# Stick-breaking attention: tile order moved into an Order class, head-by-head order in the loop, separate order for the last pair, and a new head-packing schedule

A Trainium2 kernel in raw Bass, reviewed for correctness before it was run.

## The reference

~~~python
import math
import jax, jax.numpy as jnp
from jax import lax
import numpy as np
D_MODEL = 1024
BATCH = 1
SEQ = 1024
DEPTH = 2
CHUNK = 64
Q_BLOCK = 128
N_MIXERS = 2
BRANCH_WIDTH = D_MODEL
IN_WIDTH = 4 * BRANCH_WIDTH
SB_HEADS = 16
SB_HEAD_DIM = BRANCH_WIDTH // SB_HEADS
DIFF_HEADS = 8
DIFF_HEAD_DIM = BRANCH_WIDTH // (2 * DIFF_HEADS)
N_DIFF_LAYERS = DEPTH // N_MIXERS
ALIBI_MAX_EXP = 8.0
RMS_EPS = 1e-6
NEG_INF = -1e30
kernel_name = "hybrid_stickbreak_diffattn_adaln_trunk"
def rms_norm(x, g):
    xf = x.astype(jnp.float32)
    y = xf * lax.rsqrt(jnp.mean(xf * xf, axis=-1, keepdims=True) + RMS_EPS)
    return (y * g.astype(jnp.float32)).astype(x.dtype)
def split_query_blocks(t):
    s, e = t.shape[-2], t.shape[-1]
    t = t.reshape(t.shape[:-2] + (s // Q_BLOCK, Q_BLOCK, e))
    return jnp.moveaxis(t, -3, 0)
def merge_query_blocks(t):
    nb, b, h, q, e = t.shape
    t = jnp.moveaxis(t, 0, 2).reshape(b, h, nb * q, e)
    return t.transpose(0, 2, 1, 3).reshape(b, nb * q, h * e)
def alibi_slopes(n_heads):
    exps = jnp.arange(1, n_heads + 1, dtype=jnp.float32) * (ALIBI_MAX_EXP / n_heads)
    return jnp.exp2(-exps)
def stick_breaking_attention(qkv):
    b, s, _ = qkv.shape
    q, k, v = jnp.split(qkv, 3, axis=-1)
    heads = lambda t: t.reshape(b, s, SB_HEADS, SB_HEAD_DIM).transpose(0, 2, 1, 3)
    q, k, v = heads(q), heads(k), heads(v)
    key_pos = jnp.arange(s)
    scale = SB_HEAD_DIM ** -0.5
    def block(args):
        qb, blk = args
        q_pos = blk * Q_BLOCK + jnp.arange(Q_BLOCK)
        strict = key_pos[None, :] < q_pos[:, None]
        logits = jnp.einsum('bhqd,bhsd->bhqs', qb, k).astype(jnp.float32) * scale
        log_beta = jax.nn.log_sigmoid(logits)
        log_keep = jnp.where(strict, log_beta - logits, 0.0)
        between = lax.cumsum(log_keep, axis=3, reverse=True) - log_keep
        weights = jnp.where(strict, jnp.exp(log_beta + between), 0.0)
        return jnp.einsum('bhqs,bhsd->bhqd', weights.astype(v.dtype), v)
    out = lax.map(block, (split_query_blocks(q), jnp.arange(s // Q_BLOCK)))
    return merge_query_blocks(out)
def diff_attention(qkv, lam, g_sub, lam_init):
    b, s, _ = qkv.shape
    q, k, v = jnp.split(qkv, 3, axis=-1)
    qk_heads = lambda t: t.reshape(b, s, DIFF_HEADS, 2, DIFF_HEAD_DIM).transpose(3, 0, 2, 1, 4)
    q, k = qk_heads(q), qk_heads(k)
    v = v.reshape(b, s, DIFF_HEADS, 2 * DIFF_HEAD_DIM).transpose(0, 2, 1, 3)
    lamf = lam.astype(jnp.float32)
    lam_full = jnp.exp(jnp.sum(lamf[0] * lamf[1])) - jnp.exp(jnp.sum(lamf[2] * lamf[3])) + lam_init
    slopes = alibi_slopes(DIFF_HEADS)
    key_pos = jnp.arange(s)
    key_chunk = key_pos // CHUNK
    scale = DIFF_HEAD_DIM ** -0.5
    def block(args):
        qb, blk = args
        q_pos = blk * Q_BLOCK + jnp.arange(Q_BLOCK)
        visible = key_chunk[None, :] <= (q_pos // CHUNK)[:, None]
        dist = jnp.abs(q_pos[:, None] - key_pos[None, :]).astype(jnp.float32)
        bias = jnp.where(visible[None], -slopes[:, None, None] * dist[None], NEG_INF)
        logits = jnp.einsum('nbhqd,nbhsd->nbhqs', qb, k).astype(jnp.float32) * scale + bias[None, None]
        probs = jax.nn.softmax(logits, axis=-1)
        weights = probs[0] - lam_full * probs[1]
        return jnp.einsum('bhqs,bhse->bhqe', weights.astype(v.dtype), v)
    out = lax.map(block, (split_query_blocks(q), jnp.arange(s // Q_BLOCK)))
    out = merge_query_blocks(out).reshape(b, s, DIFF_HEADS, 2 * DIFF_HEAD_DIM)
    out = rms_norm(out, g_sub) * (1.0 - lam_init)
    return out.reshape(b, s, BRANCH_WIDTH)
def diff_lambda_init(layer_idx):
    return 0.8 - 0.6 * math.exp(-0.3 * layer_idx)
def setup_inputs(seed: int = 0) -> dict:
    key = jax.random.key(seed)
    ks = jax.random.split(key, 12)
    d = D_MODEL
    f = jnp.float32
    x = jax.random.normal(ks[0], (BATCH, SEQ, d), f)
    c = jax.random.normal(ks[1], (BATCH, d), f)
    w_ada = jax.random.normal(ks[2], (DEPTH, d, 3 * d), f) * (0.5 * d ** -0.5)
    b_ada = jax.random.normal(ks[3], (DEPTH, 3 * d), f) * 0.01
    g_pre = 1.0 + 0.1 * jax.random.normal(ks[4], (DEPTH, d), f)
    g_post = 1.0 + 0.1 * jax.random.normal(ks[5], (DEPTH, d), f)
    w_in = jax.random.normal(ks[6], (DEPTH, d, IN_WIDTH), f) * d ** -0.5
    w_out = jax.random.normal(ks[7], (DEPTH, BRANCH_WIDTH, d), f) * BRANCH_WIDTH ** -0.5
    diff_lambda = 0.1 * jax.random.normal(ks[8], (N_DIFF_LAYERS, 4, DIFF_HEAD_DIM), f)
    diff_subln = 1.0 + 0.1 * jax.random.normal(ks[9], (N_DIFF_LAYERS, 2 * DIFF_HEAD_DIM), f)
    return {"x": x, "c": c, "w_ada": w_ada, "b_ada": b_ada, "g_pre": g_pre, "g_post": g_post,
            "w_in": w_in, "w_out": w_out, "diff_lambda": diff_lambda, "diff_subln": diff_subln}
def reference(x, c, w_ada, b_ada, g_pre, g_post, w_in, w_out, diff_lambda, diff_subln):
    cond = jax.nn.silu(c)
    for i in range(DEPTH):
        ada = cond @ w_ada[i] + b_ada[i]
        shift, scale, gate = jnp.split(ada[:, None, :], 3, axis=-1)
        h = rms_norm(x, g_pre[i]) * (1.0 + scale) + shift
        u = h @ w_in[i]
        mix_in, z = u[..., :3 * BRANCH_WIDTH], u[..., 3 * BRANCH_WIDTH:]
        if i % N_MIXERS == 0:
            y = stick_breaking_attention(mix_in)
        else:
            j = i // N_MIXERS
            y = diff_attention(mix_in, diff_lambda[j], diff_subln[j], diff_lambda_init(i))
        y = (y * jax.nn.silu(z)) @ w_out[i]
        x = x + gate * rms_norm(y, g_post[i])
    return x
_drawn_inputs = setup_inputs
def setup_inputs(seed=0):
    import zlib
    import numpy as np
    out = dict(_drawn_inputs(seed))
    spreads = {}
    factors = {'b_ada': 3.234}
    for name, (base, spread) in spreads.items():
        noise = np.random.default_rng([zlib.crc32(name.encode()), seed]).standard_normal(out[name].shape)
        drawn = base * np.exp(spread * noise) if base else spread * noise
        out[name] = __import__('jax').numpy.asarray(drawn.astype(out[name].dtype))
    for name, factor in factors.items():
        out[name] = (out[name] * factor).astype(out[name].dtype)
    return out
~~~

## The kernel before

This version passed the check below.

Parts that the change does not touch are left out, as marked.

~~~python
import math
import concourse.bass as bass
from concourse import mybir
F32 = mybir.dt.float32
F32R = mybir.dt.float32r
BF16 = mybir.dt.bfloat16
I32 = mybir.dt.int32
ALU = mybir.AluOpType
ACT = mybir.ActivationFunctionType
AX = mybir.AxisListType
P = 128
D = 1024
S = 1024
KT = D // P
NT = S // P
HALF = 512
PAIRS = D // P
HD = 64
GW = 2 * P
NG = NT // 2
SCALE = HD ** -0.5
CHUNK = 64
EPS = 1e-6
NEG = -1e30
DEPTH = 2
CREDIT = 32
AHEAD = NT // 2
MULS = 3
GROUP = MULS * KT
KB = 1024
def done(n):
    return CREDIT + 1 + n
def widths(i):
    w = P * (i + 1)
    return [(c, min(HALF, w - c)) for c in range(0, w, HALF)]
# ... lines 36 to 51 left out
def trunk(nc, x, c, w_ada, b_ada, g_pre, g_post, w_in, w_out, diff_lambda, diff_subln, out):
# ... lines 53 to 55 left out
    x1 = nc.dram_tensor("x_between", [S, D], F32, kind="Internal").ap()
    gate_rows = nc.dram_tensor("gate_rows", [DEPTH, D], F32, kind="Internal").ap()
# ... lines 58 to 109 left out
    m["pm"] = [nc.alloc_psum_tensor(f"bank{i}", [P, HALF], F32) for i in range(8)]
# ... lines 111 to 117 left out
    sems = {name: nc.alloc_semaphore("o_" + name) for name in (
        "gate_loaded", "squares", "summed", "mean_done", "root_done", "rstd_done", "scaled", "added", "next_squares",
        "next_mean", "next_root", "next_rstd", "next_scaled", "turned", "left_kept", "right_kept")}
    for name in ("x_loaded", "stored"):
        sems[name] = [nc.alloc_semaphore(f"o_{name}{slot}") for slot in range(2)]
# ... lines 123 to 126 left out
class Prologue:
    PIECE = 4 * P
    OPS = KT + 1
    LOW = KT // 2
    LINKS = 3 * 2
    T = ((0, 1), (6, 7), (0, 1), (6, 7), (6, 7), (4, 1), (6, 7), (4, 1))
    WARM = (24, 12)
    ACC = ((3, 4), (0, 1), (6, 7))
    ROWS = ((0, KT), (KT, 3 * KT * DEPTH), (7 * KT, KT * DEPTH), (9 * KT, KT * DEPTH), (11 * KT, 1))
    N_ROWS = 11 * KT + 1
    def __init__(self, nc, m, sb, proj, inputs):
# ... lines 138 to 156 left out
        def sem(name):
            return nc.alloc_semaphore("p_" + name)
# ... lines 159 to 300 left out
    def vector(self, dve):
# ... lines 302 to 321 left out
        def accumulate(n):
            acc, i, first = self.acc[n], 2 * n + 1, self.OPS * n
            for k in range(KT):
# ... lines 325 to 329 left out
                else:
                    dve.wait_ge(self.acc_done, first + k - 1)
                    ins = nc.vector.scalar_tensor_tensor(out=a, in0=w, scalar=cond, in1=a, op0=ALU.mult, op1=ALU.add)
                ins.then_inc(self.acc_done, 1)
            dve.wait_ge(self.acc_done, first + KT)
            nc.vector.tensor_tensor(acc[0][:, :], acc[0][:, :], acc[1][:, :], ALU.add).then_inc(self.acc_done, 1)
        def columns(batch):
# ... lines 337 to 398 left out
    def tensor(self, pe):
# ... lines 400 to 433 left out
        def project(kinds, phase, picked):
            units, first = self.units(phase)
            for n in picked:
                k, half = units[n]
                pe.wait_ge(self.hi_done, first + n + 1)
                pe.wait_ge(self.lo_done, first + n + 1)
                for kind in kinds:
                    if phase == 0 and n == 0:
# ... lines 442 to 452 left out
        pe.wait_ge(self.consts, 3)
        pe.wait_ge(self.vec_in, 16 * len(self.ROWS))
        nc.tensor.transpose(self.vec_t[:, 0:self.N_ROWS], self.vec[0:self.N_ROWS, :],
                            m["ident"][0:self.N_ROWS, 0:self.N_ROWS]).then_inc(self.vec_turned, 1)
# ... lines 457 to 483 left out
class Modulation:
    def __init__(self, nc, m, layer, tag):
        self.nc, self.m, self.layer = nc, m, layer
        self.hi_done = nc.alloc_semaphore(f"{tag}_h_hi_done")
        self.full_done = nc.alloc_semaphore(f"{tag}_h_full_done")
        self.even_done = nc.alloc_semaphore(f"{tag}_h_lo_even_done")
        self.odd_done = nc.alloc_semaphore(f"{tag}_h_lo_odd_done")
# ... lines 491 to 520 left out
class Projection:
    def __init__(self, nc, m, w_in, tag):
        self.nc, self.m, self.w_in = nc, m, w_in
        self.bank = m["pm"][6:8]
        self.loaded = [nc.alloc_semaphore(f"{tag}_w_loaded{s}") for s in range(2)]
        self.hi_done = nc.alloc_semaphore(f"{tag}_w_hi_done")
        self.lo_done = nc.alloc_semaphore(f"{tag}_w_lo_done")
        self.group_done = nc.alloc_semaphore(f"{tag}_group_done")
        self.u_done = nc.alloc_semaphore(f"{tag}_u_done")
        self.sz_done = nc.alloc_semaphore(f"{tag}_sz_done")
# ... lines 531 to 557 left out
    def split_lo(self, pool, pair, kind):
# ... lines 559 to 564 left out
        ins.then_inc(self.lo_done, 1)
    def multiply(self, pe, pair, first, last, modulation=None):
        m, nc = self.m, self.nc
        for n in range(first, last):
# ... lines 569 to 605 left out
class Packing:
    def __init__(self, nc, m, tag):
        self.nc, self.m = nc, m
        self.hi_done = nc.alloc_semaphore(f"{tag}_pack_hi_done")
        self.lo_done = nc.alloc_semaphore(f"{tag}_pack_lo_done")
        self.key_lo_done = nc.alloc_semaphore(f"{tag}_key_lo_done")
# ... lines 612 to 662 left out
class OutProjection:
    def __init__(self, nc, m, sb, layer, before=None):
# ... lines 665 to 675 left out
        def sem(name):
            return nc.alloc_semaphore(f"o_{name}")
# ... lines 678 to 703 left out
    def split_lo(self, dve, t):
        dve.wait_ge(self.hi_done, self.splits(t))
        self.nc.vector.tensor_tensor(self.y_lo[t % 2][:, :, :], self.m["y"][:, :, t * P:(t + 1) * P],
                                     self.y_hi[t % 2][:, :, :].bitcast(F32), ALU.subtract).then_inc(self.lo_done, 1)
    def multiply(self, pe, first, last, proj):
        for n in range(first, last):
            group, i = divmod(n, GROUP)
# ... lines 711 to 716 left out
            if i == 0:
                if h == 0:
                    pe.wait_ge(self.lo_done, self.splits(t))
                if t == 0:
                    pe.wait_ge(proj.sz_done, done(2 * (PAIRS - 1) + h))
                else:
                    pe.wait_ge(self.kept, 2 * (AHEAD * self.layer + t - 1) + h + 1)
            y, w = ((self.y_hi, "wo_hi"), (self.y_hi, "wo_lo"), (self.y_lo, "wo_hi"))[part]
            mm = self.nc.tensor.matmul(self.bank[h][:, :], y[t % 2][:, k, :],
                                       self.m[w][:, k, h * HALF:(h + 1) * HALF], start=(i == 0), stop=(i == GROUP - 1))
            if i == GROUP - 1:
                mm.then_inc(self.product, 1)
    def keep(self, act, t, h):
        act.wait_ge(self.product, self.products(t, h if t < AHEAD - 1 else 1))
        self.nc.scalar.activation(self.parked[t][:, h * HALF:(h + 1) * HALF], self.bank[h][:, :],
                                  ACT.Copy).then_inc(self.kept, 1)
def ahead(multiplies):
    return [[divmod(g, 2) for g in range(2 * AHEAD) if f < (g + 1) * GROUP <= l] for f, l in multiplies]
def stick_breaking(nc, m, pro, proj, outp, w_out, w_ada, gate_rows):
    TILES = 2 * NT
    ORDER = [(t // 2 % 2, t // 4 * 2 + t % 2) for t in range(TILES)]
    CH = [len(widths(i)) for _, i in ORDER]
    CAT = [sum(CH[:t]) for t in range(TILES)]
    NCH = sum(CH)
    NB = NCH + 2
    LAG = 2
    STEPS = TILES + LAG + 1
    GROUPS = 2 * NG
    L, T, O = m["pm"][0:3], m["pm"][3:5], m["pm"][5]
    assert NCH % 3 == 0 and NB % 2 == 0
    RA = 4
    KEEP = [t % 3 for t in range(TILES - 1)] + [1]
    def ring(t):
        return t % RA
    def tiles(p, s, first):
        t = s - LAG
        if t < 0:
            return [] if first else [(p - 1, t + TILES)]
        return [(p, t)] if t < TILES else []
    def groups(p, s, first):
        g, odd = divmod(s - LAG - 2, 2)
        if odd or (first and g < 0):
            return []
        return [(p, g)] if g >= 0 else [(p - 1, g + GROUPS)]
    def attention(s):
        i, n = ORDER[s][1], (s - LAG) % TILES
        ns = 114 * (i + 1) + 60 + 109 * (ORDER[n][1] + 1)
        if s == LAG:
            ns += 8 * 109
        if (s - LAG) % 2 == 0:
            ns += 236 * (2 * ((s - LAG - 2) // 2 % GROUPS // 2) + 2)
        return ns
    MATMUL = 227
    COST = [attention(s) for s in range(TILES)]
    STEP = (sum(COST) + 8 * GROUP * MATMUL) / TILES
    WORK = shares(8 * GROUP, [max(0.0, STEP - c) for c in COST])
    END = [next(s for s in range(TILES) if WORK[s][1] >= (g + 1) * GROUP) for g in range(8)]
    Z_AT = [[half for half in range(2) if END[half] == s] for s in range(TILES)] + [[]] * (STEPS - TILES)
    U_AT = [[divmod(g, 2) for g in range(6) if END[2 + g] == s] for s in range(TILES)]
    SPLITS = [1, END[1] + 2, END[3] + 2, min(END[5] + 2, TILES - 1)]
    SPLIT_AT = [[kind for kind in range(4) if SPLITS[kind] == s] for s in range(TILES)]
    LAST_Z = shares(2 * GROUP, [1] * 3 + [0] * (STEPS - 3))
    LAST_Z_AT = [[half for half in range(2) if LAST_Z[s][0] < (half + 1) * GROUP <= LAST_Z[s][1]] for s in range(STEPS)]
    HI_AT = {0: (3, 4, 5), TILES - 2: (0, 1), TILES - 1: (2,)}
    LO_AT = {0: (2,), 1: (3,), TILES - 2: (0,), TILES - 1: (1,)}
    ADA_AT = {s: k for k, s in enumerate((1, 2, 4, 6, 8, 10, 11, 13))}
    ADA_GROUP = 5
    OUT = shares(KT, [0] * 7 + [1] * 5 + [0] * (STEPS - 12))
    MULTIPLY = shares(AHEAD * 2 * GROUP, [0] * 12 + [1] * (STEPS - 12))
    AHEAD_AT = [{10: (0, 1), 14: (2,), 16: (3,), STEPS - 1: (AHEAD,)}.get(s, ()) for s in range(STEPS)]
    def sem(name):
        return nc.alloc_semaphore("s_" + name)
    logits, gates, scanned, weighted = sem("logits"), sem("gates"), sem("scanned"), sem("weighted")
    turned, hi_done, lo_done = sem("turned"), sem("hi_done"), sem("lo_done")
    o_done, part_done, y_done = sem("o_done"), sem("part_done"), sem("y_done")
    zsig, summed = sem("zsig"), sem("summed")
    ada_in, ada_summed, ada_done, ada_kept = sem("ada_loaded"), sem("ada_summed"), sem("ada_done"), sem("ada_kept")
    chain, gate_turned, gate_kept = sem("chain"), sem("gate_turned"), sem("gate_kept")
    gate_rows_sb = m["o_part"]
    pack = HeadPacking(nc, m, "s")
    def last_batch_before(p, t):
        if t >= RA:
            return NB * p + 2 + CAT[t - RA] + CH[t - RA] - 1
        prev = max(u for u in range(TILES) if ring(u) == ring(t))
        return NB * (p - 1) + 2 + CAT[prev] + CH[prev] - 1
    def last_weighted_before(p, t):
        users = [u for u in range(TILES) if KEEP[u] == KEEP[t]]
        return TILES * p + max(u for u in users if u < t) if t > users[0] else TILES * (p - 1) + users[-1]
    with nc.Block() as block:
        @block.sync
        def _(sp):
            pro.sync(sp)
            proj.load(sp, 0, 3)
            sp.wait_ge(pro.chain, pro.LINKS)
            sp.wait_ge(pro.lam_sum, 2)
            def ada(p, *ks):
                layer, at = (0, 2 * D + (HALF if p else 0)) if isinstance(p, int) else (1, (p - 1) * HALF)
                for k in ks:
                    sp.wait_ge(ada_summed, done(KT * p + k - 1))
# ... lines 816 to 825 left out
            pair(0)
            with sp.Fori(1, PAIRS - 1) as p:
                pair(p)
            ada(PAIRS - 1, 0, 1, 2, 3, 4)
            sp.wait_ge(proj.group_done, done(8 * PAIRS - 1))
            outp.load_weights(sp, w_out)
            ada(PAIRS - 1, 5, 6, 7)
            sp.wait_ge(gate_kept, 1)
            sp.dma_start(gate_rows.rearrange("l (k f) -> (l k) f", f=P),
                         gate_rows_sb[0:DEPTH * KT, 0:P]).then_inc(outp.gate_stored, 16)
        @block.tensor
        def _(pe):
            for q in (outp.product, proj.group_done, logits, turned, o_done, ada_done):
                pe.sem_inc(q, CREDIT)
            def score(p, t):
                h, i = ORDER[t]
                qs = m["q"][h][:, i * P:(i + 1) * P]
                if t in (0, 2):
                    pack.ready(pe, p, h)
                for n, (k0, w) in enumerate(widths(i)):
                    ch = CAT[t] + n
                    bank = L[ch % 3]
                    pe.wait_ge(gates, done(NCH * p + ch - 3))
                    diag = k0 + w == P * (i + 1)
                    nc.tensor.matmul(bank[:, 0:w], qs, m["k_hi"][h][:, k0:k0 + w], start=True, stop=False)
                    mm = nc.tensor.matmul(bank[:, 0:w], qs, m["k_lo"][h][:, k0:k0 + w], start=False, stop=not diag)
                    if diag:
                        mm = nc.tensor.matmul(bank[:, w - P:w], m["ident_b"][:, :], m["mask_b"][:, :],
                                              start=False, stop=True)
                    mm.then_inc(logits, 1)
            def turn(p, t):
                i = ORDER[t][1]
                pe.wait_ge(weighted, done(TILES * p + t))
                a = m["sa"][ring(t)]
                for n, (k0, w) in enumerate(widths(i)):
                    b = 2 + CAT[t] + n
                    pe.wait_ge(lo_done, done(NB * p + b - 2))
                    for j in range(w // P):
                        at = S - P * (i + 1) + k0 + j * P
                        mm = nc.tensor.transpose(T[b % 2][:, j * P:(j + 1) * P], a[:, at:at + P], m["ident"][:, :])
                    mm.then_inc(turned, 1)
            def values(p, g):
                h, gg = g % 2, g // 2
                pe.wait_ge(lo_done, done(NB * p + 2 + CAT[2 * g + 1] + CH[2 * g + 1] - 1))
                pe.wait_ge(y_done, done(GROUPS * p + g - 1))
                if g == ADA_GROUP:
                    pe.wait_ge(ada_summed, done(KT * p + KT - 1))
                    for j in range(HALF // P):
                        mm = nc.tensor.matmul(O[:, GW + j:GW + j + 1], m["ada_acc"][:, j * P:(j + 1) * P],
                                              m["ones"][:, 0:1], start=True, stop=True)
                    mm.then_inc(ada_done, 1)
                tiles = 2 * gg + 2
                for j in range(tiles):
                    c0 = P if j == tiles - 1 else 0
                    for w in (m["wt_hi"], m["wt_lo"]):
                        mm = nc.tensor.matmul(O[:, c0:GW], m["v"][h][:, j, :], w[:, j, c0:GW],
                                              start=(j == 0 and w is m["wt_hi"]),
                                              stop=(j == tiles - 1 and w is m["wt_lo"]))
                mm.then_inc(o_done, 1)
            def turn_values(p):
                for b in range(2):
                    pe.wait_ge(proj.u_done, done(6 * p + 4 + b))
                    pe.wait_ge(lo_done, done(NB * p + b - 2))
                    for j in range(4):
                        at = (4 * b + j) * P
                        mm = nc.tensor.transpose(T[b][:, j * P:(j + 1) * P], m["uv"][:, at:at + P], m["ident"][:, :])
                    mm.then_inc(turned, 1)
            def share(p, s, project, part):
# ... lines 894 to 906 left out
                proj.multiply(pe, p + 1, max(f, z) - z, max(l, z) - z)
            def pair(p, first, project):
                for s in range(TILES if project else STEPS):
                    if s < TILES:
# ... lines 911 to 914 left out
                    if s == LAG:
                        turn_values(p)
                    for q, t in tiles(p, s, first):
                        turn(q, t)
                    share(p, s, project, 1)
            pro.tensor(pe)
            pair(0, True, True)
            with pe.Fori(1, PAIRS - 1) as p:
                pair(p, False, True)
            pair(PAIRS - 1, False, False)
            pe.wait_ge(chain, 4)
            nc.tensor.transpose(T[0][0:DEPTH * KT, 0:P], m["gate_col"][:, :], m["ident"][:, :]).then_inc(gate_turned, 1)
        @block.scalar
        def _(act):
            for q in (proj.hi_done, proj.u_done, outp.hi_done, pack.hi_done, gates, hi_done, part_done, zsig):
                act.sem_inc(q, CREDIT)
            def sigmoids(p, t):
                i = ORDER[t][1]
                for n, (k0, w) in enumerate(widths(i)):
                    ch = CAT[t] + n
                    at = S - P * (i + 1) + k0
                    act.wait_ge(logits, done(NCH * p + ch))
                    if n == 0:
                        act.wait_ge(turned, done(last_batch_before(p, t)))
                        act.wait_ge(weighted, done(last_weighted_before(p, t)))
                    nc.scalar.activation(m["sa"][ring(t)][:, at:at + w], L[ch % 3][:, 0:w], ACT.Sigmoid, scale=SCALE)
                    nc.scalar.activation(m["keep"][KEEP[t]][:, at:at + w], L[ch % 3][:, 0:w], ACT.Sigmoid,
                                         scale=-SCALE).then_inc(gates, 1)
            def weights_hi(p, t):
                i = ORDER[t][1]
                for n, (k0, w) in enumerate(widths(i)):
                    b = 2 + CAT[t] + n
                    act.wait_ge(turned, done(NB * p + b))
                    if n == 0:
                        act.wait_ge(o_done, done(GROUPS * p + t // 2 - 1))
                    c0 = (t % 2) * P
                    dst = m["wt_hi"][:, k0 // P:(k0 + w) // P, c0:c0 + P]
                    nc.scalar.activation(dst, T[b % 2][:, 0:w].rearrange("p (j q) -> p j q", q=P),
                                         ACT.Copy).then_inc(hi_done, 1)
            def other_part(p, g):
                h = g % 2
                own, other = slice(HD * h, HD * h + HD), slice(HD - HD * h, 2 * HD - HD * h)
                act.wait_ge(o_done, done(GROUPS * p + g))
                act.wait_ge(summed, done(GROUPS * p + g - 1))
                nc.scalar.activation(m["o_part"][own, :], O[other, 0:GW], ACT.Copy).then_inc(part_done, 1)
            def z_gate(p, half):
                y = m["y"][:, :, :].rearrange("r k t -> r (k t)")
                act.wait_ge(proj.group_done, done(8 * p + 6 + half))
                nc.scalar.activation(y[:, bass.ds(p * S + half * HALF, HALF)], proj.bank[half][:, :],
                                     ACT.Sigmoid).then_inc(zsig, 1)
            def values_hi(p):
                for b in range(2):
                    act.wait_ge(turned, done(NB * p + b))
                    act.wait_ge(o_done, done(GROUPS * p - 1))
                    t3 = T[b][:, :].rearrange("p (j d) -> p j d", d=P)
                    nc.scalar.activation(m["v"][0][:, 4 * b:4 * b + 4, 0:HD], t3[:, :, 0:HD], ACT.Copy)
                    nc.scalar.activation(m["v"][1][:, 4 * b:4 * b + 4, HD:P], t3[:, :, HD:P],
                                         ACT.Copy).then_inc(hi_done, 1)
            def pack_hi(p, n):
                if n in (0, 1):
                    act.wait_ge(proj.u_done, done(6 * p + 2 * n + 1))
                if n == 0:
                    act.wait_ge(logits, done(NCH * (p - 1) + CAT[TILES - 3] + CH[TILES - 3] - 1))
                if n == 3:
                    act.wait_ge(logits, done(NCH * p - 1))
                pack.hi(act, n)
            def keep_u(p, kind, half, bank=None):
                if kind == 2:
                    act.wait_ge(turned, done(NB * (p - 1) + half))
                proj.keep(act, p, kind, half, pack, bank)
            def pair(p, first, project):
                for s in range(TILES if project else STEPS):
                    for t in () if project else AHEAD_AT[s]:
                        act.wait_ge(y_done, done(GROUPS * p + 2 * (t // 2) + 1))
                        outp.split_hi(act, t)
                    if s < TILES:
                        sigmoids(p, s)
                    for kind in SPLIT_AT[s] if project else ():
                        proj.split_hi(act, p + 1, kind)
                    if s == LAG:
                        values_hi(p)
                    for q, g in groups(p, s, first):
                        other_part(q, g)
                    for q, t in tiles(p, s, first):
                        weights_hi(q, t)
                    for n in HI_AT.get(s, ()):
                        if n >= 3 and not first:
                            pack_hi(p, n)
                        if n < 3 and project:
                            pack_hi(p + 1, n)
                    for half in (Z_AT if project else LAST_Z_AT)[s]:
# ... lines 1006 to 1021 left out
            pair(0, True, True)
            with act.Fori(1, PAIRS - 1) as p:
                pair(p, False, True)
            pair(PAIRS - 1, False, False)
        @block.vector
        def _(dve):
            for q in (outp.lo_done, proj.sz_done, pack.lo_done, pack.key_lo_done, scanned, lo_done, summed,
                      ada_kept, ada_summed, y_done):
                dve.sem_inc(q, CREDIT)
            pro.vector(dve)
            def scan(p, t):
                i = ORDER[t][1]
                at = S - P * (i + 1)
                dve.wait_ge(gates, done(NCH * p + CAT[t] + CH[t] - 1))
                keep = m["keep"][KEEP[t]][:, at:S][:, ::-1]
                nc.vector.tensor_tensor_scan(keep, keep, keep, 1.0, ALU.mult, ALU.bypass).then_inc(scanned, 1)
            def weights_lo(p, t):
                i = ORDER[t][1]
                for n, (k0, w) in enumerate(widths(i)):
                    b = 2 + CAT[t] + n
                    dve.wait_ge(hi_done, done(NB * p + b))
                    c0 = (t % 2) * P
                    js = slice(k0 // P, (k0 + w) // P)
                    nc.vector.tensor_tensor(m["wt_lo"][:, js, c0:c0 + P],
                                            T[b % 2][:, 0:w].rearrange("p (j q) -> p j q", q=P),
                                            m["wt_hi"][:, js, c0:c0 + P].bitcast(F32),
                                            ALU.subtract).then_inc(lo_done, 1)
            def add_parts(p, g):
                h, gg = g % 2, g // 2
                own = slice(HD * h, HD * h + HD)
                dve.wait_ge(part_done, done(GROUPS * p + g))
                if g == ADA_GROUP:
                    n = HALF // P
                    at = 2 * KT + (n if p else 0) if isinstance(p, int) else 3 * KT + n * (p - 1)
                    dve.wait_ge(ada_done, done(p))
                    cols = m["ada_cols"][:, :, :].rearrange("p l f -> p (l f)")[:, bass.ds(at, n)]
                    nc.vector.tensor_tensor(cols, O[:, GW:GW + n], cols, ALU.add).then_inc(ada_kept, 1)
                nc.vector.tensor_tensor(O[own, 0:GW], O[own, 0:GW], m["o_part"][own, :], ALU.add).then_inc(summed, 1)
                dve.wait_ge(summed, done(GROUPS * p + g))
                y = m["y"][own, :, :].rearrange("r k t -> r (k t)")[:, bass.ds(p * S + gg * GW, GW)]
                nc.vector.tensor_tensor(y, O[own, 0:GW], y, ALU.mult).then_inc(y_done, 1)
            def z_gate(p, half):
                y = m["y"][:, :, :].rearrange("r k t -> r (k t)")
# ... lines 1065 to 1078 left out
            def finish_ada():
# ... lines 1080 to 1086 left out
                tt = nc.vector.tensor_tensor
                dve.wait_ge(ada_kept, done(PAIRS - 1))
                link(nc.vector.scalar_tensor_tensor(out=m["mul_col"][1][:, :], in0=ada[:, 4 * KT:5 * KT], scalar=1.0,
                                                    in1=g[:, 1, 0:KT], op0=ALU.add, op1=ALU.mult))
# ... lines 1091 to 1095 left out
                dve.wait_ge(gate_turned, 1)
                dve.wait_ge(y_done, done(GROUPS * PAIRS - 1))
                nc.vector.tensor_copy(gate_rows_sb[0:DEPTH * KT, 0:P], T[0][0:DEPTH * KT, 0:P]).then_inc(gate_kept, 1)
            def values_lo(p):
                for b in range(2):
                    dve.wait_ge(hi_done, done(NB * p + b))
                    t3 = T[b][:, :].rearrange("p (j d) -> p j d", d=P)
                    js = slice(4 * b, 4 * b + 4)
                    nc.vector.tensor_tensor(m["v"][0][:, js, HD:P], t3[:, :, 0:HD],
                                            m["v"][0][:, js, 0:HD].bitcast(F32), ALU.subtract)
                    nc.vector.tensor_tensor(m["v"][1][:, js, 0:HD], t3[:, :, HD:P],
                                            m["v"][1][:, js, HD:P].bitcast(F32), ALU.subtract).then_inc(lo_done, 1)
            def pair(p, first, project):
                for s in range(TILES if project else STEPS):
                    for t in () if project else AHEAD_AT[s]:
# ... lines 1111 to 1133 left out
            pair(0, True, True)
            with dve.Fori(1, PAIRS - 1) as p:
                pair(p, False, True)
            pair(PAIRS - 1, False, False)
            finish_ada()
        @block.gpsimd
        def _(pool):
            for q in (proj.lo_done, weighted):
                pool.sem_inc(q, CREDIT)
            pro.gpsimd(pool)
            pool.wait_ge(pro.one_set, 3)
            def weigh(p, t):
                i = ORDER[t][1]
                at = S - P * (i + 1)
                pool.wait_ge(scanned, done(TILES * p + t))
                a = m["sa"][ring(t)]
                nc.gpsimd.tensor_tensor(a[:, at:S], a[:, at:S], m["keep"][KEEP[t]][:, at + 1:S + 1],
                                        ALU.mult).then_inc(weighted, 1)
            def pair(p, project):
                for s in range(TILES if project else STEPS):
                    if s < TILES:
                        weigh(p, s)
# ... lines 1156 to 1165 left out
def differential(nc, m, pro, proj, outp, w_out):
    MAPS = 2
    BCH = [len(widths(t)) for t in range(NT)]
    BAT = [sum(BCH[:t]) for t in range(NT)]
    CAT = [MAPS * b for b in BAT]
    NCH = MAPS * sum(BCH)
    NB = sum(BCH) + 2
    LAG = 2
    STEPS = NT + LAG + 1
    L, T, O = m["pm"][0:3], m["pm"][3:5], m["pm"][5]
    RA = 3
    assert NCH % 3 == 0 and NB % 2 == 0
    def ring(t):
        return t % RA
    EARLY = 2
    Z = shares(2 * GROUP, [1] * EARLY + [0] * (STEPS - EARLY))
    QK = shares(4 * GROUP, [0] * EARLY + [14] + [4 + t for t in range(EARLY + 1, NT)] + [0] * (STEPS - NT))
    V = shares(2 * GROUP, [0] * NT + [1] * (STEPS - NT))
    Z_AT, U_AT, SPLIT_AT = schedule(Z, QK, V, (2, 1, 1))
    OUT = shares(KT, [0] * 4 + [1] * 3 + [0] * (STEPS - 7))
    MULTIPLY = shares(AHEAD * 2 * GROUP, [0] * 7 + [1] * (STEPS - 7))
    AHEAD_AT = [{7: (0, 1), 8: (2,), 9: (3,), STEPS - 1: (AHEAD,)}.get(s, ()) for s in range(STEPS)]
    def sem(name):
        return nc.alloc_semaphore("d_" + name)
# ... lines 1190 to 1209 left out
    with nc.Block() as block:
        @block.sync
        def _(sp):
            for kind in range(2, 4):
                proj.load(sp, 0, kind)
            with sp.Fori(0, PAIRS - 1) as p:
                for kind in range(4):
                    proj.load(sp, p + 1, kind)
            sp.wait_ge(proj.group_done, done(8 * PAIRS - 1))
            outp.load_weights(sp, w_out)
        @block.tensor
        def _(pe):
            for q in (proj.group_done, logits, turned, o_done, sum_done):
                pe.sem_inc(q, CREDIT)
            def score(p, t, n):
# ... lines 1225 to 1227 left out
                for c, (k0, w) in enumerate(widths(t)):
                    ch = CAT[t] + n * BCH[t] + c
                    bank = L[ch % 3]
                    pe.wait_ge(biased, done(NCH * p + ch - 3))
                    nc.tensor.matmul(bank[:, 0:w], qs, m["k_hi"][n][:, k0:k0 + w], start=True, stop=False)
                    nc.tensor.matmul(bank[:, 0:w], qs, m["k_lo"][n][:, k0:k0 + w], start=False,
                                     stop=True).then_inc(logits, 1)
            def turn(p, t):
                pe.wait_ge(weighted, done(NT * p + t))
                a = m["a"][ring(t)]
                for n, (k0, w) in enumerate(widths(t)):
                    b = 2 + BAT[t] + n
                    pe.wait_ge(lo_done, done(NB * p + b - 2))
                    for j in range(w // P):
                        at = S - P * (t + 1) + k0 + j * P
                        mm = nc.tensor.transpose(T[b % 2][:, j * P:(j + 1) * P], a[:, at:at + P], m["ident"][:, :])
                    mm.then_inc(turned, 1)
            def values(p, g):
                pe.wait_ge(lo_done, done(NB * p + 2 + BAT[2 * g + 1] + BCH[2 * g + 1] - 1))
                pe.wait_ge(log_done, done(NG * p + g - 1))
                tiles = 2 * g + 2
# ... lines 1249 to 1259 left out
            def turn_values(p):
                for b in range(2):
                    pe.wait_ge(proj.u_done, done(6 * p + 4 + b))
                    pe.wait_ge(lo_done, done(NB * p + b - 2))
                    for j in range(4):
                        at = (4 * b + j) * P
# ... lines 1266 to 1297 left out
        def _(act):
# ... lines 1299 to 1314 left out
            def keep_u(p, kind, half):
                if kind == 2:
                    act.wait_ge(turned, done(NB * (p - 1) + half))
                proj.keep(act, p, kind, half, pack)
            def weights_hi(p, t):
                for n, (k0, w) in enumerate(widths(t)):
                    b = 2 + BAT[t] + n
                    act.wait_ge(turned, done(NB * p + b))
                    if n == 0:
                        act.wait_ge(o_done, done(NG * p + t // 2 - 1))
# ... lines 1325 to 1328 left out
            def keep_output(p, g):
# ... lines 1330 to 1333 left out
                else:
                    act.wait_ge(y_done, done(NG * p + g - 2))
                nc.scalar.activation(m["sub_sq"][g % 2][:, :], O[:, 0:GW], ACT.Square).then_inc(o_squared, 1)
                nc.scalar.activation(m["sub_o"][g % 2][:, :], O[:, 0:GW], ACT.Copy).then_inc(o_kept, 1)
# ... lines 1338 to 1345 left out
            def z_gate(p):
                y = m["y"][:, :, :].rearrange("r k t -> r (k t)")[:, bass.ds(p * S, S)]
                act.wait_ge(proj.sz_done, done(2 * p + 1))
                act.wait_ge(y_done, done(NG * p - 1))
                nc.scalar.activation(m["z_sig"][:, :], y, ACT.Sigmoid).then_inc(zsig, 1)
                act.preload_act_table_set("natural_log_exp_and_others")
            def values_hi(p):
                for b in range(2):
                    act.wait_ge(turned, done(NB * p + b))
                    act.wait_ge(o_done, done(NG * p - 1))
                    t3 = T[b][:, :].rearrange("p (j d) -> p j d", d=P)
                    nc.scalar.activation(m["v"][0][:, 4 * b:4 * b + 4, :], t3, ACT.Copy).then_inc(hi_done, 1)
            def pack_hi(p, n):
                if n in (0, 2):
                    act.wait_ge(proj.u_done, done(6 * p + n + 1))
                if n == 0:
                    act.wait_ge(logits, done(NCH * p - 1))
                pack.hi(act, n)
            def pair(p, project):
                for s in range(STEPS):
                    for t in () if project else AHEAD_AT[s]:
                        act.wait_ge(y_done, done(NG * p + t // 2))
                        outp.split_hi(act, t)
                    if s >= 5 and s % 2 == 1:
# ... lines 1370 to 1413 left out
        def _(dve):
# ... lines 1415 to 1435 left out
            def add_bias(p, t):
                if t == 0:
                    dve.wait_ge(halved, done(p - 1))
                for n in range(MAPS):
# ... lines 1440 to 1442 left out
                    for c, (k0, w) in enumerate(widths(t)):
                        ch = CAT[t] + n * BCH[t] + c
                        at = S - P * (t + 1) + k0
                        mx = col(t, "max", 2 * n + c)
                        dve.wait_ge(logits, done(NCH * p + ch))
                        dve.sem_inc(seen, 1)
                        nc.vector.tensor_tensor_reduce(
                            out=x[:, at:at + w], in0=L[ch % 3][:, 0:w], in1=m["bias"][:, at:at + w], scale=1.0,
                            scalar=-3e38, op0=ALU.add, op1=ALU.max, accum_out=st[:, mx:mx + 1]).then_inc(biased, 1)
                    dve.wait_ge(biased, done(NCH * p + ch))
                    mx, neg = col(t, "max", 2 * n), col(t, "neg", n)
                    if BCH[t] == 2:
# ... lines 1455 to 1474 left out
            def weights_lo(p, t):
                for n, (k0, w) in enumerate(widths(t)):
                    b = 2 + BAT[t] + n
                    dve.wait_ge(hi_done, done(NB * p + b))
                    c0 = (t % 2) * P
                    js = slice(k0 // P, (k0 + w) // P)
# ... lines 1481 to 1493 left out
            def values_lo(p):
                for b in range(2):
                    dve.wait_ge(hi_done, done(NB * p + b))
                    t3 = T[b][:, :].rearrange("p (j d) -> p j d", d=P)
                    js = slice(4 * b, 4 * b + 4)
# ... lines 1499 to 1531 left out
        def _(pool):
# ... lines 1533 to 1535 left out
            def norm_output(p, g):
# ... lines 1537 to 1543 left out
                y = m["y"][:, :, :].rearrange("r k t -> r (k t)")[:, bass.ds(p * S + g * GW, GW)]
                nc.gpsimd.tensor_tensor(y, o, y, ALU.mult).then_inc(y_done, 1)
            def pair(p, project):
                for s in range(STEPS):
# ... lines 1548 to 1561 left out
def project_out(nc, m, sb, sems, layer, outp, source, target, gate_rows, next_proj):
    FRESH = NT - AHEAD
# ... lines 1564 to 1571 left out
    T = [m["pm"][4:6], m["pm"][6:8]]
# ... lines 1573 to 1577 left out
    BEFORE = NT * layer
    LOADS = 16 * (NT // 2) * layer
# ... lines 1580 to 1764 left out
_INS = ["x", "c", "w_ada", "b_ada", "g_pre", "g_post", "w_in", "w_out", "diff_lambda", "diff_subln"]
def kernel(**inputs):
# ... lines 1767 to 1771 left out
    for name in _INS:
# ... lines 1773 to 1776 left out
        args[name] = nc.dram_tensor(f"in_{name}_dram", a.shape, mybir.dt.from_np(a.dtype), kind="ExternalInput").ap()
    args["out"] = nc.dram_tensor("out_dram", [S, D], F32, kind="ExternalOutput").ap()
# ... lines 1779 to 1782 left out
~~~

## The change

The stick-breaking layer stops alternating heads. In all pairs but the last it runs all of head 0 and then all of head 1, in group order 0, 3, 1, 2, so that heavy and light tiles mix and each head's packing for the next pair has many steps of slack. The last pair keeps an ascending order, so finished token tiles can feed the output projection early. An `Order` class carries tiles, chunk counts and offsets, and `of(p)` picks the order. The packing steps in `HI_AT` and `LO_AT` are spread to about one piece per step.

~~~diff
--- before.py
+++ after.py
@@ -731,20 +731,30 @@
         self.nc.scalar.activation(self.parked[t][:, h * HALF:(h + 1) * HALF], self.bank[h][:, :],
                                   ACT.Copy).then_inc(self.kept, 1)
 def ahead(multiplies):
     return [[divmod(g, 2) for g in range(2 * AHEAD) if f < (g + 1) * GROUP <= l] for f, l in multiplies]
+class Order:
+    def __init__(self, groups):
+        self.groups = groups
+        self.tiles = [(h, 2 * gg + j) for h, gg in groups for j in range(2)]
+        self.ch = [len(widths(i)) for _, i in self.tiles]
+        self.at = [sum(self.ch[:t]) for t in range(len(self.tiles))]
+        self.chunks = sum(self.ch)
+    def first(self, h):
+        return [head for head, _ in self.tiles].index(h)
 def stick_breaking(nc, m, pro, proj, outp, w_out, w_ada, gate_rows):
     TILES = 2 * NT
-    ORDER = [(t // 2 % 2, t // 4 * 2 + t % 2) for t in range(TILES)]
-    CH = [len(widths(i)) for _, i in ORDER]
-    CAT = [sum(CH[:t]) for t in range(TILES)]
-    NCH = sum(CH)
+    LOOP = Order([(h, gg) for h in range(2) for gg in (0, 3, 1, 2)])
+    LAST = Order([(0, 0), (0, 1), (1, 0), (1, 1), (0, 2), (1, 2), (0, 3), (1, 3)])
+    NCH = LOOP.chunks
+    def of(p):
+        return LAST if isinstance(p, int) and p == PAIRS - 1 else LOOP
     NB = NCH + 2
     LAG = 2
     STEPS = TILES + LAG + 1
     GROUPS = 2 * NG
     L, T, O = m["pm"][0:3], m["pm"][3:5], m["pm"][5]
-    assert NCH % 3 == 0 and NB % 2 == 0
+    assert NCH % 3 == 0 and NB % 2 == 0 and LAST.chunks == NCH
     RA = 4
     KEEP = [t % 3 for t in range(TILES - 1)] + [1]
     def ring(t):
         return t % RA
@@ -758,14 +768,14 @@
         if odd or (first and g < 0):
             return []
         return [(p, g)] if g >= 0 else [(p - 1, g + GROUPS)]
     def attention(s):
-        i, n = ORDER[s][1], (s - LAG) % TILES
-        ns = 114 * (i + 1) + 60 + 109 * (ORDER[n][1] + 1)
+        i, n = LOOP.tiles[s][1], (s - LAG) % TILES
+        ns = 114 * (i + 1) + 60 + 109 * (LOOP.tiles[n][1] + 1)
         if s == LAG:
             ns += 8 * 109
         if (s - LAG) % 2 == 0:
-            ns += 236 * (2 * ((s - LAG - 2) // 2 % GROUPS // 2) + 2)
+            ns += 236 * (2 * LOOP.groups[(s - LAG - 2) // 2 % GROUPS][1] + 2)
         return ns
     MATMUL = 227
     COST = [attention(s) for s in range(TILES)]
     STEP = (sum(COST) + 8 * GROUP * MATMUL) / TILES
@@ -776,10 +786,10 @@
     SPLITS = [1, END[1] + 2, END[3] + 2, min(END[5] + 2, TILES - 1)]
     SPLIT_AT = [[kind for kind in range(4) if SPLITS[kind] == s] for s in range(TILES)]
     LAST_Z = shares(2 * GROUP, [1] * 3 + [0] * (STEPS - 3))
     LAST_Z_AT = [[half for half in range(2) if LAST_Z[s][0] < (half + 1) * GROUP <= LAST_Z[s][1]] for s in range(STEPS)]
-    HI_AT = {0: (3, 4, 5), TILES - 2: (0, 1), TILES - 1: (2,)}
-    LO_AT = {0: (2,), 1: (3,), TILES - 2: (0,), TILES - 1: (1,)}
+    HI_AT = {1: (3,), 2: (4,), 3: (5,), TILES - 4: (0,), TILES - 3: (1,), TILES - 2: (2,)}
+    LO_AT = {2: (2,), 4: (3,), TILES - 3: (0,), TILES - 2: (1,)}
     ADA_AT = {s: k for k, s in enumerate((1, 2, 4, 6, 8, 10, 11, 13))}
     ADA_GROUP = 5
     OUT = shares(KT, [0] * 7 + [1] * 5 + [0] * (STEPS - 12))
     MULTIPLY = shares(AHEAD * 2 * GROUP, [0] * 12 + [1] * (STEPS - 12))
@@ -793,13 +803,12 @@
     ada_in, ada_summed, ada_done, ada_kept = sem("ada_loaded"), sem("ada_summed"), sem("ada_done"), sem("ada_kept")
     chain, gate_turned, gate_kept = sem("chain"), sem("gate_turned"), sem("gate_kept")
     gate_rows_sb = m["o_part"]
     pack = HeadPacking(nc, m, "s")
+    def last_batch(p, t):
+        return NB * p + 2 + of(p).at[t] + of(p).ch[t] - 1
     def last_batch_before(p, t):
-        if t >= RA:
-            return NB * p + 2 + CAT[t - RA] + CH[t - RA] - 1
-        prev = max(u for u in range(TILES) if ring(u) == ring(t))
-        return NB * (p - 1) + 2 + CAT[prev] + CH[prev] - 1
+        return last_batch(p, t - RA) if t >= RA else last_batch(p - 1, t - RA + TILES)
     def last_weighted_before(p, t):
         users = [u for u in range(TILES) if KEEP[u] == KEEP[t]]
         return TILES * p + max(u for u in users if u < t) if t > users[0] else TILES * (p - 1) + users[-1]
     with nc.Block() as block:
@@ -837,14 +846,14 @@
         def _(pe):
             for q in (outp.product, proj.group_done, logits, turned, o_done, ada_done):
                 pe.sem_inc(q, CREDIT)
             def score(p, t):
-                h, i = ORDER[t]
+                h, i = of(p).tiles[t]
                 qs = m["q"][h][:, i * P:(i + 1) * P]
-                if t in (0, 2):
+                if t == of(p).first(h):
                     pack.ready(pe, p, h)
                 for n, (k0, w) in enumerate(widths(i)):
-                    ch = CAT[t] + n
+                    ch = of(p).at[t] + n
                     bank = L[ch % 3]
                     pe.wait_ge(gates, done(NCH * p + ch - 3))
                     diag = k0 + w == P * (i + 1)
                     nc.tensor.matmul(bank[:, 0:w], qs, m["k_hi"][h][:, k0:k0 + w], start=True, stop=False)
@@ -853,21 +862,21 @@
                         mm = nc.tensor.matmul(bank[:, w - P:w], m["ident_b"][:, :], m["mask_b"][:, :],
                                               start=False, stop=True)
                     mm.then_inc(logits, 1)
             def turn(p, t):
-                i = ORDER[t][1]
+                i = of(p).tiles[t][1]
                 pe.wait_ge(weighted, done(TILES * p + t))
                 a = m["sa"][ring(t)]
                 for n, (k0, w) in enumerate(widths(i)):
-                    b = 2 + CAT[t] + n
+                    b = 2 + of(p).at[t] + n
                     pe.wait_ge(lo_done, done(NB * p + b - 2))
                     for j in range(w // P):
                         at = S - P * (i + 1) + k0 + j * P
                         mm = nc.tensor.transpose(T[b % 2][:, j * P:(j + 1) * P], a[:, at:at + P], m["ident"][:, :])
                     mm.then_inc(turned, 1)
             def values(p, g):
-                h, gg = g % 2, g // 2
-                pe.wait_ge(lo_done, done(NB * p + 2 + CAT[2 * g + 1] + CH[2 * g + 1] - 1))
+                h, gg = of(p).groups[g]
+                pe.wait_ge(lo_done, done(last_batch(p, 2 * g + 1)))
                 pe.wait_ge(y_done, done(GROUPS * p + g - 1))
                 if g == ADA_GROUP:
                     pe.wait_ge(ada_summed, done(KT * p + KT - 1))
                     for j in range(HALF // P):
@@ -928,11 +937,11 @@
         def _(act):
             for q in (proj.hi_done, proj.u_done, outp.hi_done, pack.hi_done, gates, hi_done, part_done, zsig):
                 act.sem_inc(q, CREDIT)
             def sigmoids(p, t):
-                i = ORDER[t][1]
+                i = of(p).tiles[t][1]
                 for n, (k0, w) in enumerate(widths(i)):
-                    ch = CAT[t] + n
+                    ch = of(p).at[t] + n
                     at = S - P * (i + 1) + k0
                     act.wait_ge(logits, done(NCH * p + ch))
                     if n == 0:
                         act.wait_ge(turned, done(last_batch_before(p, t)))
@@ -940,20 +949,20 @@
                     nc.scalar.activation(m["sa"][ring(t)][:, at:at + w], L[ch % 3][:, 0:w], ACT.Sigmoid, scale=SCALE)
                     nc.scalar.activation(m["keep"][KEEP[t]][:, at:at + w], L[ch % 3][:, 0:w], ACT.Sigmoid,
                                          scale=-SCALE).then_inc(gates, 1)
             def weights_hi(p, t):
-                i = ORDER[t][1]
+                i = of(p).tiles[t][1]
                 for n, (k0, w) in enumerate(widths(i)):
-                    b = 2 + CAT[t] + n
+                    b = 2 + of(p).at[t] + n
                     act.wait_ge(turned, done(NB * p + b))
                     if n == 0:
                         act.wait_ge(o_done, done(GROUPS * p + t // 2 - 1))
                     c0 = (t % 2) * P
                     dst = m["wt_hi"][:, k0 // P:(k0 + w) // P, c0:c0 + P]
                     nc.scalar.activation(dst, T[b % 2][:, 0:w].rearrange("p (j q) -> p j q", q=P),
                                          ACT.Copy).then_inc(hi_done, 1)
             def other_part(p, g):
-                h = g % 2
+                h = of(p).groups[g][0]
                 own, other = slice(HD * h, HD * h + HD), slice(HD - HD * h, 2 * HD - HD * h)
                 act.wait_ge(o_done, done(GROUPS * p + g))
                 act.wait_ge(summed, done(GROUPS * p + g - 1))
                 nc.scalar.activation(m["o_part"][own, :], O[other, 0:GW], ACT.Copy).then_inc(part_done, 1)
@@ -973,9 +982,9 @@
             def pack_hi(p, n):
                 if n in (0, 1):
                     act.wait_ge(proj.u_done, done(6 * p + 2 * n + 1))
                 if n == 0:
-                    act.wait_ge(logits, done(NCH * (p - 1) + CAT[TILES - 3] + CH[TILES - 3] - 1))
+                    act.wait_ge(logits, done(NCH * (p - 1) + LOOP.at[TILES // 2] - 1))
                 if n == 3:
                     act.wait_ge(logits, done(NCH * p - 1))
                 pack.hi(act, n)
             def keep_u(p, kind, half, bank=None):
@@ -984,9 +993,9 @@
                 proj.keep(act, p, kind, half, pack, bank)
             def pair(p, first, project):
                 for s in range(TILES if project else STEPS):
                     for t in () if project else AHEAD_AT[s]:
-                        act.wait_ge(y_done, done(GROUPS * p + 2 * (t // 2) + 1))
+                        act.wait_ge(y_done, done(GROUPS * p + LAST.groups.index((1, t // 2))))
                         outp.split_hi(act, t)
                     if s < TILES:
                         sigmoids(p, s)
                     for kind in SPLIT_AT[s] if project else ():
@@ -1029,26 +1038,26 @@
                       ada_kept, ada_summed, y_done):
                 dve.sem_inc(q, CREDIT)
             pro.vector(dve)
             def scan(p, t):
-                i = ORDER[t][1]
+                i = of(p).tiles[t][1]
                 at = S - P * (i + 1)
-                dve.wait_ge(gates, done(NCH * p + CAT[t] + CH[t] - 1))
+                dve.wait_ge(gates, done(NCH * p + of(p).at[t] + of(p).ch[t] - 1))
                 keep = m["keep"][KEEP[t]][:, at:S][:, ::-1]
                 nc.vector.tensor_tensor_scan(keep, keep, keep, 1.0, ALU.mult, ALU.bypass).then_inc(scanned, 1)
             def weights_lo(p, t):
-                i = ORDER[t][1]
+                i = of(p).tiles[t][1]
                 for n, (k0, w) in enumerate(widths(i)):
-                    b = 2 + CAT[t] + n
+                    b = 2 + of(p).at[t] + n
                     dve.wait_ge(hi_done, done(NB * p + b))
                     c0 = (t % 2) * P
                     js = slice(k0 // P, (k0 + w) // P)
                     nc.vector.tensor_tensor(m["wt_lo"][:, js, c0:c0 + P],
                                             T[b % 2][:, 0:w].rearrange("p (j q) -> p j q", q=P),
                                             m["wt_hi"][:, js, c0:c0 + P].bitcast(F32),
                                             ALU.subtract).then_inc(lo_done, 1)
             def add_parts(p, g):
-                h, gg = g % 2, g // 2
+                h, gg = of(p).groups[g]
                 own = slice(HD * h, HD * h + HD)
                 dve.wait_ge(part_done, done(GROUPS * p + g))
                 if g == ADA_GROUP:
                     n = HALF // P
@@ -1142,9 +1151,9 @@
                 pool.sem_inc(q, CREDIT)
             pro.gpsimd(pool)
             pool.wait_ge(pro.one_set, 3)
             def weigh(p, t):
-                i = ORDER[t][1]
+                i = of(p).tiles[t][1]
                 at = S - P * (i + 1)
                 pool.wait_ge(scanned, done(TILES * p + t))
                 a = m["sa"][ring(t)]
                 nc.gpsimd.tensor_tensor(a[:, at:S], a[:, at:S], m["keep"][KEEP[t]][:, at + 1:S + 1],
~~~

## The check

The check is the build for the chip, then a run in the instruction-level simulator with its race detector on. The run must end, and the outputs must be finite and agree with the reference within bounds. The ways it can end:

A. it passes
B. a data race: two accesses to the same memory (SBUF, PSUM or DRAM) that nothing orders, a PSUM bank conflict among them
C. a semaphore race: a wait that different increments can meet, or an increment or clear that is not ordered with a wait and can change what the wait sees
D. deadlock or hang: instructions wait on each other for ever, whether the build finds the cycle, the simulator stops, or the run times out
E. NaN or inf turns up in an output or on the way
F. wrong values: finite, but they differ from the reference by more than the check allows
G. a read of memory that was never written or still holds another tile's data, or an access out of bounds
H. the build refuses the kernel: no space, an operand or instruction that the hardware rules do not allow, or a check of the builder such as low-precision accumulation
I. the chip stops the program with an error

## The review, before the run

**Counts.** `LOOP.ch` is 1,1,2,2,1,1,2,2 twice, which is 24. `LAST.ch` is eight ones and eight twos, also 24. NCH = 24 and NB = 26 therefore hold for both orders, and the `ch % 3` and `b % 2` bank rotations stay continuous across pairs. `of(p)` yields LAST only for the Python int 7. Inside `Fori`, `p` and `p - 1` give LOOP, and the final pair's carried-over tiles use `p - 1` = 6, also LOOP. Safe.

**sa ring and keep.** `last_batch_before` waits for tile t-4, or for tile t+12 of the pair before. At pair 0, t = 0 the index is -26+2+18 = -6, which the credit covers. `KEEP` does not depend on the order. Column S of `keep` is read but lies outside the `at:S` writes. Safe.

**wt, O, v.** `weights_hi` waits on `o_done` of the previous group, and `values` waits on `y_done` of the previous group. Head and group now come from `of(p).groups[g]` in PE, ACT and DVE alike. Safe.

**z gate.** Group 1 is now (0,3), so it needs z half 1 at step 6. The costs sum to 27328, STEP is 4432, and END is about [1,4,5,8,9,11,13,15]. Half 1 is thus gated at step 4. `add_parts` also waits on its own `summed`, issued after the gate, before it reads `y`. Safe.

**Projection.** SPLITS become 1, 6, 10, 13, each ahead of the first matmul that uses the piece. u is kept at steps 5, 8, 9, 11, 13, 15, so `pack_hi(p+1, 0)` at 12 and `pack_hi(p+1, 1)` at 13 find `u_done` met.

**Head 0 repack.** It waits for logits chunk `LOOP.at[8] - 1` = 11, the last chunk of head 0 in the loop order. Pair p is always LOOP when `project` is true. Safe.

**AHEAD.** `LAST.groups.index((1, t // 2))` gives 2, 3, 5. Those groups finish at steps 8, 10, 14, before steps 10, 14 and 18 need them. Safe.

**Head 1 packing, the least trusted place.** `LO_AT = {2: (2,), 4: (3,), ...}` puts the last low part of head 1 in DVE step 4. In LOOP, head 1 starts at tile 8, so there is slack. In LAST, `first(1)` is 4. `score(7, 4)` calls `pack.ready(pe, p, h)`, which must cover `k_lo[1]`, because the next matmuls read it.

The old table put the piece at step 1 for a first use at tile 2, always one step early. Here the margin is zero, and the order inside the DVE step decides. That body is not shown.

- PE step 4 blocks at `score(7, 4)`, before `values(7, 0)` and `turn(7, 2)`.
- DVE step 4 also holds `scan(7, 4)`. It needs `gates` at done(168+4) = 205, which needs `sigmoids(7, 4)`, which needs `logits` 205 from the blocked score.
- `add_parts(7, 0)` needs `part_done` 89, through `o_done` from the blocked `values`.
- `weights_lo(7, 2)` needs `hi_done` done(186) = 219, through `turned` from the blocked `turn`.

If any of these three precedes the low packing in the DVE step, PE waits for DVE, and DVE waits for PE directly or through ACT. Only packing at the very top of the step escapes.

The visible ACT step places `HI_AT` after `sigmoids`, `other_part` and `weights_hi`. The old tables paired HI 3 with LO 2 in step 0, and HI 0 with LO 0 in step 14. With LO at the top of the DVE step, that pairing would have stalled DVE until the end of the ACT step. Both facts suggest the low packing sits late in the DVE step.

HI 5 at step 3 is early enough. `pack.hi(act, n)` takes no pair index, so it cannot be waiting on a per-pair low count.

Pair 0 skips pieces n >= 3 on ACT, and its head 1 starts at tile 8. Pairs 1 to 6 also start head 1 at tile 8. The hazard therefore appears only in the last pair.

**Numerics.** The arithmetic is unchanged; only the order of independent groups moves.

Chances: A 27%, B 5%, C 2%, D 59%, E 1%, F 3%, G 1%, H 2%, I 0%.
Forecast: D

## The result

The version deadlocked.

~~~text
DeadlockException: Deadlock detected!
simulate(): machine quiescent with 21 timeline(s) still parked — deadlock:
  core 0 I-2094: parked on SemWait { wait: SyncWait { sync_type: semaphore, id: 209, ant_name: Some("s_pack_lo_done"), wait_mode: sem_ge_imm, wait_value: Some(64), wait_reg: None }, receive_overhead_ns: 12 }
  core 0 I-330: parked on SemWait { wait: SyncWait { sync_type: semaphore, id: 202, ant_name: Some("s_ada_summed"), wait_mode: sem_ge_imm, wait_value: Some(91), wait_reg: None }, receive_overhead_ns: 0 }
  core 0 I-3500: parked on SemWait { wait: SyncWait { sync_type: semaphore, id: 189, ant_name: Some("s_logits"), wait_mode: sem_ge_imm, wait_value: Some(205), wait_reg: None }, receive_overhead_ns: 4 }
  core 0 I-4532: parked on SemWait { wait: SyncWait { sync_type: semaphore, id: 197, ant_name: Some("s_part_done"), wait_mode: sem_ge_imm, wait_value: Some(89), wait_reg: None }, receive_overhead_ns: 7 }
  core 0 I-4534: parked on DeviceAcquire { device: Engine { engine: DVE, component: WAIT_STAGE }, role: OTHER, parts: DeviceParts { mask: 65535, mode: 0 } }
  core 0 I-4536: parked on DeviceAcquire { device: Engine { engine: DVE, component: WAIT_STAGE }, role: OTHER, parts: DeviceParts { mask: 65535, mode: 0 } }
  core 0 I-4538: parked on DeviceAcquire { device: Engine { engine: DVE, component: WAIT_STAGE }, role: OTHER, parts: DeviceParts { mask: 65535, mode: 0 } }
  core 0 I-4540: parked on DeviceAcquire { device: Engine { engine: DVE, component: WAIT_STAGE }, role: OTHER, parts: DeviceParts { mask: 65535, mode: 0 } }
  core 0 I-4891: parked on SemWait { wait: SyncWait { sync_type: semaphore, id: 191, ant_name: Some("s_scanned"), wait_mode: sem_ge_imm, wait_value: Some(149), wait_reg: None }, receive_overhead_ns: 35 }
  core 0 I-4893: parked on DeviceAcquire { device: Engine { engine: Pool, component: WAIT_STAGE }, role: OTHER, parts: DeviceParts { mask: 65535, mode: 0 } }
  core 0 I-4895: parked on DeviceAcquire { device: Engine { engine: Pool, component: WAIT_STAGE }, role: OTHER, parts: DeviceParts { mask: 65535, mode: 0 } }
  core 0 I-4897: parked on DeviceAcquire { device: Engine { engine: Pool, component: WAIT_STAGE }, role: OTHER, parts: DeviceParts { mask: 65535, mode: 0 } }
  core 0 I-4899: parked on DeviceAcquire { device: Engine { engine: Pool, component: WAIT_STAGE }, role: OTHER, parts: DeviceParts { mask: 65535, mode: 0 } }
  core 0 I-4901: parked on DeviceAcquire { device: Engine { engine: Pool, component: WAIT_STAGE }, role: OTHER, parts: DeviceParts { mask: 65535, mode: 0 } }
[cut]
~~~

## The repair

A later version passed the same check. Against the failing version:

~~~diff
--- before.py
+++ after.py
@@ -782,19 +782,19 @@
     WORK = shares(8 * GROUP, [max(0.0, STEP - c) for c in COST])
     END = [next(s for s in range(TILES) if WORK[s][1] >= (g + 1) * GROUP) for g in range(8)]
     Z_AT = [[half for half in range(2) if END[half] == s] for s in range(TILES)] + [[]] * (STEPS - TILES)
     U_AT = [[divmod(g, 2) for g in range(6) if END[2 + g] == s] for s in range(TILES)]
     SPLITS = [1, END[1] + 2, END[3] + 2, min(END[5] + 2, TILES - 1)]
     SPLIT_AT = [[kind for kind in range(4) if SPLITS[kind] == s] for s in range(TILES)]
     LAST_Z = shares(2 * GROUP, [1] * 3 + [0] * (STEPS - 3))
     LAST_Z_AT = [[half for half in range(2) if LAST_Z[s][0] < (half + 1) * GROUP <= LAST_Z[s][1]] for s in range(STEPS)]
     HI_AT = {1: (3,), 2: (4,), 3: (5,), TILES - 4: (0,), TILES - 3: (1,), TILES - 2: (2,)}
-    LO_AT = {2: (2,), 4: (3,), TILES - 3: (0,), TILES - 2: (1,)}
+    LO_AT = {2: (2,), 3: (3,), TILES - 3: (0,), TILES - 2: (1,)}
     ADA_AT = {s: k for k, s in enumerate((1, 2, 4, 6, 8, 10, 11, 13))}
     ADA_GROUP = 5
     OUT = shares(KT, [0] * 7 + [1] * 5 + [0] * (STEPS - 12))
     MULTIPLY = shares(AHEAD * 2 * GROUP, [0] * 12 + [1] * (STEPS - 12))
     AHEAD_AT = [{10: (0, 1), 14: (2,), 16: (3,), STEPS - 1: (AHEAD,)}.get(s, ()) for s in range(STEPS)]
     def sem(name):
         return nc.alloc_semaphore("s_" + name)
     logits, gates, scanned, weighted = sem("logits"), sem("gates"), sem("scanned"), sem("weighted")
     turned, hi_done, lo_done = sem("turned"), sem("hi_done"), sem("lo_done")
~~~

## Why

**The fault.** Two lines meet. `LO_AT = {2: (2,), 4: (3,), ...}` puts the last low part of head 1 in DVE step 4. `LAST` begins with groups (0,0) and (0,1), which are four tiles of head 0, so `LAST.first(1)` is 4. In the last pair, the step that makes the piece is therefore the step that first needs it.

**Code order, last pair, step 4.**

- PE: `score(7, 4)` reaches `pack.ready(pe, p, h)` ahead of its matmuls, and only the last of these increments `logits` for the chunk.
- ACT: `sigmoids(7, 4)` comes ahead of `other_part(7, 0)` in the printed `pair` body. `groups` gives g = 0 at s = 4.
- DVE: `add_parts(7, 0)` also belongs to step 4, as does piece 3 of the low packing. The order of the two lies in a body that is left out. The tool's list fits only `add_parts` first.

**Who waits for whom.** `done(n)` is 33 + n.

- `s_pack_lo_done` at 64 is n = 31 = 4·7 + 3, counting four low pieces per pair: piece 3 of pair 7. That fits the wait in `pack.ready`.
- `s_logits` at 205 is n = 172 = 24·7 + 4. `LAST.at[4]` is 4, so this is ACT in `sigmoids(7, 4)`. The increment belongs to `score(7, 4)`, behind PE's wait.
- `s_part_done` at 89 is n = 56 = 8·7 + 0. This is DVE in `add_parts(7, 0)`. The increment belongs to `other_part(7, 0)`, behind ACT's wait.
- The low packing that would raise `s_pack_lo_done` stands behind `add_parts(7, 0)`. Four later instructions are parked at the DVE wait stage.

PE waits for DVE, DVE for ACT, and ACT for PE.

Two other parked waits are victims. Pool wants `s_scanned` at 149, n = 116 = 16·7 + 4, which is `scan(7, 4)`. DVE's foremost wait is on `part_done` and not on `gates`, so that scan has not been reached. The sync engine wants `s_ada_summed` at 91, n = 58 = 8·7 + 2, the wait before load k = 3. `ADA_AT` lists k = 2 at step 4, which agrees with a DVE stopped there.

Pairs 1 to 6 use `LOOP`, where `first(1)` is 8, so piece 3 is ready long before. The loop runs through and only the last pair stops.

**The repair.** The only changed entry is `4: (3,)`, now `3: (3,)`. At s = 3, `divmod(s - LAG - 2, 2)` is (-1, 1), so `groups` is empty and no `add_parts` runs. The low packing now precedes `add_parts(7, 0)` in DVE order, and it needs nothing from step 4. The last high piece of pieces 3 to 5, `HI_AT` entry `3: (5,)`, also falls in step 3. This cures the cycle; no wait is weakened. The same entry moves in pairs 1 to 6, where piece 3 already had slack. `HI_AT`, the other `LO_AT` entries, `Order`, `of` and the ring waits stay as they were in the failing version.

**Not settled.** The tool does not name the engines of the five semaphore waits, which are inferred from the semaphores and values, and its output is cut after 14 of the 21 parked timelines. The bodies of `pack.ready` and of the DVE step are left out. Where `values(7, 0)` stands in the PE step is not shown, but ACT stops ahead of the point where that would matter.

## On a chip

The same program would be expected to hang on a chip, since the cycle is made of the kernel's own semaphore waits and no simulator rule is involved. The Trainium skill's "Debugging Trainium Hangs" names an unsatisfiable set of semaphore waits as a cause of kernel hangs, and its "PSUM — Partial Sum Buffer" page describes the ScalarE and VectorE queues as strict FIFO. It was not run on a chip.

## The review in hindsight

The review forecast D and found the place. The deciding step was "Here the margin is zero, and the order inside the DVE step decides", reached by comparing `LO_AT` with `first(1)` = 4 in `LAST`. It then computed two of the values that the tool printed, `part_done` 89 and `logits` 205, and inferred the late position of the low packing from the old tables and the printed ACT step.

One link is drawn differently from the run. It says that `add_parts(7, 0)` waits "through `o_done` from the blocked `values`". The tool shows ACT parked earlier, on `logits` 205 in `sigmoids(7, 4)`, which the printed ACT body places before `other_part`. So `part_done` could not come whether `values(7, 0)` had run or not. The review listed three possible blockers on DVE; the run picks `add_parts`. Neither point changes the verdict.

## What to carry to other kernels

When a change moves both the step that produces something and the order of its first use, recompute the margin for every variant of the order, the peeled last iteration included. Here the loop order left slack and only the last pair had none. If producer and first user fall in the same step on different engines, write out each engine's order inside that step and look for a wait ahead of the producer that leads back to the user. Before moving the producer to an earlier step, check that its inputs are issued by then, that the memory it writes is no longer being read, and that nothing ahead of it on its engine waits on the user.
